# A change to a kernel

A Trainium2 kernel in raw Bass. Each change is traced through the code before it is run; then its result is given, and at the end why.

## The inputs

From the reference program:

~~~python
D_MODEL = 1024
BATCH = 1
SEQ = 1024
DEPTH = 1
ATT_HEADS = 8
HEAD_DIM = 64
D_ATT = ATT_HEADS * HEAD_DIM
Q_BLOCK = 128
ATT_SCALE = HEAD_DIM ** -0.5
FORGET_BIAS_MEAN = 2.0
D_CONV = 256
CONV_WIDTH = 31
POOL_WINDOWS = (2, 4, 8, 16)
N_POOL = len(POOL_WINDOWS)
POOL_GROUP = 64
D_POOL = N_POOL * POOL_GROUP
D_MIX = D_ATT + D_CONV + D_POOL
D_IN = 3 * D_ATT + ATT_HEADS + 2 * D_CONV + D_POOL
D_FF = 2816
FFN_CONV_WIDTH = 3
EPS = 1e-6
NEG = -1e30
DEPTH_2 = 2
CHUNK = 64
N_A_LAYERS = DEPTH_2 // 2
N_B_LAYERS = DEPTH_2 - N_A_LAYERS
RET_HEADS = 8
RET_QK_DIM = D_MODEL // RET_HEADS
RET_V_DIM = 2 * RET_QK_DIM
RET_QK_WIDTH = RET_HEADS * RET_QK_DIM
RET_WIDTH = RET_HEADS * RET_V_DIM
RET_IN_WIDTH = 2 * RET_QK_WIDTH + 2 * RET_WIDTH
DIFF_HEADS = 8
DIFF_HEAD_DIM = D_MODEL // (2 * DIFF_HEADS)
DIFF_V_DIM = 2 * DIFF_HEAD_DIM
DIFF_QK_WIDTH = DIFF_HEADS * 2 * DIFF_HEAD_DIM
DIFF_WIDTH = DIFF_HEADS * DIFF_V_DIM
DIFF_IN_WIDTH = DIFF_QK_WIDTH + DIFF_WIDTH
def setup_inputs(seed=0):
    out = dict(first_inputs(seed))
    for name, value in second_inputs(seed + 1).items():
        if name != "x":
            out[name + "_2"] = value
    return out
def setup_inputs(seed=0):
    import zlib
    import numpy as np
    out = dict(_drawn_inputs(seed))
    spreads = {}
    factors = {'q_norm_g': 7.245,
     'k_norm_g': 6.254,
     'conv_ln_g': 4.063,
     'conv_ln_b': 3.712,
     'post_norm_2': 2.973,
     'kv_norm_2': 3.611,
     'lam_q2_2': 24.224,
     'lam_k2_2': 200.0,
     'sub_norm_b_2': 105.061,
     'lam_k1_2': 3.436}
    for name, (base, spread) in spreads.items():
        noise = np.random.default_rng([zlib.crc32(name.encode()), seed]).standard_normal(out[name].shape)
        drawn = base * np.exp(spread * noise) if base else spread * noise
        out[name] = __import__('jax').numpy.asarray(drawn.astype(out[name].dtype))
    for name, factor in factors.items():
        out[name] = (out[name] * factor).astype(out[name].dtype)
    return out
~~~

## The kernel

This version passes the check below. Parts that the changes do not touch are left out, as marked.

~~~python
from contextlib import ExitStack
import math
import numpy as np
import concourse.bass as bass
from concourse import mybir
from concourse.alu_op_type import AluOpType as ALU
F32 = mybir.dt.float32
F32R = mybir.dt.float32r
BF16 = mybir.dt.bfloat16
ACT = mybir.ActivationFunctionType
AX = mybir.AxisListType.X
P = 128
S = 1024
D = 1024
KT = D // P
# ... lines 16 to 22 left out
FF_TILES = 22
RET_HEADS = 8
DIFF_HEADS = 8
LAMBDA_INIT = 0.8 - 0.6 * math.exp(-0.3 * 1)
UNIT = 2048
# ... lines 28 to 44 left out
U_MIX = 0
# ... lines 46 to 48 left out
UP_FIRST = 4
# ... lines 50 to 54 left out
U_RET = U_DOWN + DOWN_UNITS
U_DIFF = U_RET + 4 * RET_HEADS
U_WOB = U_DIFF + 2 * DIFF_HEADS
U_WOA = U_RET + 4 * (RET_HEADS - 1)
NU = U_WOB + 8
def build(nc, io, counts, stop=None):
    made = {"pe": {}, "act": {}, "dve": {}}
    with ExitStack() as ctx:
# ... lines 63 to 70 left out
        K = 1024
        A = at("A", [P, KT, S], F32, 0)
        HH = at("HH", [P, KT, S], F32R, 32 * K)
        HL = at("HL", [P, KT, S], F32R, 64 * K)
        XR = at("XR", [P, KT, S], F32, 32 * K)
        RAW = at("RAW", [P, UNIT], F32, 96 * K)
        rbx = at("rbx", [P, S], F32, 104 * K)
        WH = [at(f"WH{n}", [P, UNIT], F32R, (112 + 8 * n) * K) for n in range(2)]
        WL = [at(f"WL{n}", [P, UNIT], F32R, (128 + 8 * n) * K) for n in range(2)]
# ... lines 80 to 99 left out
        def work(name, shape, dt, off):
            return at(name, shape, dt, W0 + off)
        def ps(name, cols):
            return ctx.enter_context(nc.psum_tensor(name, [P, cols], F32))
        PB = [ps("PB0", 1024), ps("PB1", 1024)]
# ... lines 105 to 107 left out
        def sem(name):
            return ctx.enter_context(nc.semaphore(name))
# ... lines 110 to 117 stand in the diff
        x_in = [sem(f"x_in{n}") for n in range(KT)]
        con_in = sem("con_in")
        tabs = sem("tabs")
        spilled = sem("spilled")
        reloaded = sem("reloaded")
        w_in = [sem(f"w_in{n}") for n in range(KT // 2)]
        x_again = [sem(f"x_again{n}") for n in range(4)]
        stored = sem("stored")
        conv_taps = sem("conv_taps")
        pooled = sem("pooled")
        swapped = sem("swapped")
# ... lines 129 to 132 left out
        summed = sem("summed")
        x_out = [sem(f"x_out{n}") for n in range(4)]
        x_back = sem("x_back")
        u_out = [sem("u_out0"), sem("u_out1")]
# ... lines 137 to 141 left out
        def p_(name, n=0, m=None):
            a, k = PAR[name]
            return par[:, a + n:a + n + (k - n if m is None else m)]
# ... lines 145 to 168 left out
            def mark(self, name):
                assert name not in self.names, name
                self.names[name] = len(self.names) + 1
                return 1
        def at_mark(x, other, name, i=None):
            got = counts.get(other, {}).get(x.phase)
            if got is None:
                return 1
            base, per, names = got
            return base + names[name] if i is None else i * per + (base + names[name])
        def done_in(other, phase, name):
            got = counts.get(other, {}).get(phase)
            return got[0] + got[2][name] if got else 1
# ... lines 182 to 191 left out
        def mm3(pe, out, wh, wl, xh, xl, start, stop):
            first = pe.e.matmul(out, wh, xh, start=start, stop=False)
# ... lines 194 to 206 left out
        def dense(pe, out, slot, tile, xh, xl, name, nk=KT, koff=0, kstride=P, toff=1024,
                  woff=0, start=True, stop=True):
            last = None
            for h in range(2):
                for k in range(nk):
# ... lines 212 to 214 left out
                    last, first = mm3(pe, out[:, h * HALF:(h + 1) * HALF],
# ... lines 216 to 225 left out
        def dense_unit(pe, outs, slot, xh, xl, names, order=range(KT), each=None, begun=False, step=None):
            order = list(order)
            for k in order:
                if pe.tiles_of:
                    pe.e.wait_ge(dve_done, tile_ready(pe, k))
                for tile in range(2):
                    for h in range(2):
                        c = tile * 1024 + k * P
                        last, first = mm3(pe, outs[tile][:, h * HALF:(h + 1) * HALF],
# ... lines 235 to 248 left out
        def warm(pe, bank, n, cols=HALF):
# ... lines 250 to 265 left out
        def norm1_pe(pe, ph):
# ... lines 267 to 282 left out
            for k in first_tiles():
                for tile in range(2):
                    for h in range(2):
                        c = tile * 1024 + k * P
                        last, first = mm3(pe, PB[tile][:, h * HALF:(h + 1) * HALF],
# ... lines 288 to 296 left out
        def norm1_act(act, ph):
# ... lines 298 to 300 left out
            for c in range(KT // 2):
                e.wait_ge(w_in[c], 16)
                ins = e.activation(first_chunk(WH[0], c), first_chunk(RAW, c), ACT.Copy)
# ... lines 304 to 318 left out
        def norm1_dve(dve, ph):
# ... lines 320 to 348 left out
            def low(k):
                e.wait_ge(act_done, at_mark(dve, "act", f"hi{k}"))
                e.tensor_tensor(HL[:, k, :], A[:, k, :], HH[:, k, :].bitcast(F32), ALU.subtract).then_inc(
                    dve_done, dve.mark(f"lo{k}"))
# ... lines 353 to 398 left out
        FIRST_BANKS = [PB[m // 2][:, half_of(m % 2)] for m in range(4)] + [TB[0], TB[1], OB[0], OB[1]]
        TOKEN_BANKS = [tuple(PB[0][:, half_of(b)] for b in range(2)), tuple(PB[1][:, half_of(b)] for b in range(2)),
# ... lines 401 to 456 left out
            def store(a, b):
                e.wait_ge(dve_done, at_mark(act, "dve", f"add{b - 1}_0"))
                e.dma_start(io["out"].rearrange("(k p) s -> p k s", p=P)[:, a:b, :],
                            A[:, a:b, half_of(0)]).then_inc(stored, 16)
# ... lines 461 to 569 left out
        OUT_BANKS = [PB[0], PB[1], TBB, OBB] * 2
# ... lines 571 to 605 left out
        def out_dve(dve, ph, u0, add, nth=0):
# ... lines 607 to 784 left out
        DB, AO = OB[1], OB[0]
# ... lines 786 to 825 left out
        def project(pe, part, i, u0, ahead, freed, bank=DB, begun=False):
# ... lines 827 to 993 left out
        def norm_half_act(act, x, h, i, bank=DB):
# ... lines 995 to 1015 left out
        def rope_half_act(act, x, h, i, bank=DB, first=False):
            act.e.wait_ge(pe_done, at_mark(act, "pe", f"D{x}{h}", i))
            act.e.activation(rope_buffers(x, h, i, first)[0], bank[:, :], ACT.Copy).then_inc(act_done, act.mark(f"raw{x}{h}"))
        def rope_half_dve(dve, x, h, i, first=False):
# ... lines 1020 to 1031 left out
        def value_half_act(act, h, i, bank=DB):
# ... lines 1033 to 1379 left out
        def first_norms_act(act):
            e = act.e
            def half(n):
                x, h = FIRST[n]
                e.wait_ge(pe_done, at_mark(act, "pe", f"D{x}{h}"))
                bank = PB["qk".index(x)][:, h * HALF:(h + 1) * HALF]
# ... lines 1386 to 1445 left out
        def taps(dve, js):
            for d in js:
                wd = p_("dw", CONV_W - 1 - d, 1)
                if d == 0:
                    ins = dve.e.tensor_scalar(cacc[:, 0, :], hc[:, 0, :], wd, p_("dwb", 0, 1), ALU.mult, ALU.add)
                else:
                    dve.e.wait_ge(dve_done, done_in("dve", *tap_before[0]))
                    ins = dve.e.scalar_tensor_tensor(cacc[:, 0, d:], hc[:, 0, 0:S - d], wd, cacc[:, 0, d:],
# ... lines 1454 to 1573 left out
        def att_dve(dve, ph):
# ... lines 1575 to 1594 left out
            for g in range(2):
                cols = slice(g * HALF, (g + 1) * HALF)
                dve.e.wait_ge(act_done, at_mark(dve, "act", f"hi{k}_{g}"))
                dve.e.tensor_tensor(HL[:, k, cols], oT[:, cols], HH[:, k, cols].bitcast(F32),
                                    ALU.subtract).then_inc(dve_done, dve.mark(f"lo{k}_0" if g == 0 else f"lo{k}"))
            conv_out_dve(dve)
# ... lines 1601 to 1606 stand in the diff
        XH += [at(f"XH{p}", [P, 4, HALF], F32R, (32 + 8 * (p - 3)) * K) for p in range(3, 7)]
        XL += [at(f"XL{p}", [P, 4, HALF], F32R, (64 + 8 * (p - 3)) * K) for p in range(3, 7)]
        XF += [at(f"XF{p}", [P, 4, HALF], F32, (64 + 8 * (p - 3)) * K) for p in range(3, 7)]
        G0 = work("G0", [P, S], F32, 0)
        V0 = work("V0", [P, S], F32, 4 * K)
        G = at("G", [P, 2, S], F32, 0)
        V = at("V", [P, 2, S], F32, 8 * K)
        m2 = at("m2", [P, 2, HALF], F32, 16 * K)
        qb = at("qb", [P, 2, HALF], F32, 20 * K)
        rb = at("rb", [P, 2, HALF], F32, 24 * K)
        UP_PHASES = ("ffn_up0", "ffn_up", "ffn_up_last")
        UP_LOOPS = (FF_TILES - UP_FIRST) // 2 - 2
        GATE, VAL = (PB[0], TBB), (PB[1], OBB)
        QUARTERS = {"11": (0, 0), "12": (0, 1), "21": (1, 0), "22": (1, 1)}
        PIECES = [("21", ALU.add, "22"), ("11", ALU.add, "12"), ("11", ALU.add, "22"), ("21", ALU.subtract, "11"),
                  ("22",), ("11",), ("12", ALU.subtract, "22")]
# ... lines 1623 to 1629 stand in the diff
        def x_quarter(name):
            k, h = QUARTERS[name]
            return A[:, 4 * k:4 * k + 4, h * HALF:(h + 1) * HALF]
        def piece(part, p):
            return part[p // 4][:, p % 4 * HALF:(p % 4 + 1) * HALF]
        def bank(j, n):
            return ((VAL, 0), (GATE, 1), (GATE, 0), (VAL, 1))[n][0][j][:, half_of(((0, 1, 0, 1))[n])]
        def up_at(other, t, name):
            it = (t - UP_FIRST) // 2
            ph, i = (UP_PHASES[0], 0) if it == 0 else (UP_PHASES[1], it - 1) if it <= UP_LOOPS else (UP_PHASES[2], 0)
            got = counts.get(other, {}).get(ph)
            return got[0] + i * got[1] + got[2][name] if got else 1
# ... lines 1642 to 1647 left out
        def counted(x, i, each, n):
            it = {UP_PHASES[0]: 0, UP_PHASES[1]: 1, UP_PHASES[2]: UP_LOOPS + 1}[x.phase]
            return it * each + n if i is None else i * each + (it * each + n)
# ... lines 1651 to 1666 left out
        def tag(j):
            return f"{j - UP_FIRST + 2}" if j >= UP_FIRST - 2 else f"first{j}"
# ... lines 1669 to 1680 left out
        def up_pe(pe, ph):
            def product(p, j, n, i):
                if j:
                    pe.e.wait_ge(dve_done, at_mark(pe, "dve", f"w{p}_0", i))
                else:
                    pe.e.wait_ge(dve_done, at_prev(pe, "dve", f"w{p}_1", i))
                    if ph == UP_PHASES[0]:
                        pe.e.wait_ge(dve_done, done_in("dve", "ffn_first", f"x{p}"))
                for k in range(4):
                    c = slice(p % 4 * HALF + k * P, p % 4 * HALF + (k + 1) * P)
                    wh, wl = WH[p // 4][:, c], WL[p // 4][:, c]
                    pe.e.matmul(bank(j, n), wh, XH[p][:, k, :], start=p < 4 and k == 0, stop=False, skip_group_check=True)
                    pe.e.matmul(bank(j, n), wh, XL[p][:, k, :], start=False, stop=False, skip_group_check=True)
                    mm = pe.e.matmul(bank(j, n), wl, XH[p][:, k, :], start=False, stop=k == 3, skip_group_check=True)
                mm.then_inc(pe_done, pe.mark(f"M{p}_{j}"))
            def body(i):
                for j in range(2):
                    pe.e.wait_ge(dve_done, at_prev(pe, "dve", f"cv_{j}", i))
                    pe.e.wait_ge(dve_done, at_prev(pe, "dve", f"cg_{j}", i))
                    product(0, j, 0, i)
# ... lines 1701 to 1711 stand in the diff
            if p == 0:
# ... lines 1713 to 1722 stand in the diff
                                XH[p][:, :, :].bitcast(F32), ALU.subtract).then_inc(dve_done, dve.mark(f"x{p}"))
        def piece_high(act, p, j, t):
            source = piece(WLF, p) if len(PIECES[p]) == 3 else raw_quarter(t % 2, PIECES[p][0])
            act.e.activation(piece(WH, p), source, ACT.Copy).then_inc(act_done, act.mark(f"wh{p}_{j}"))
        def piece_low(dve, p, j, t, i):
            dve.e.wait_ge(act_done, at_mark(dve, "act", f"wh{p}_{j}", i))
            source = piece(WLF, p) if len(PIECES[p]) == 3 else raw_quarter(t % 2, PIECES[p][0])
            dve.e.tensor_tensor(piece(WL, p), source, piece(WH, p).bitcast(F32), ALU.subtract).then_inc(
                dve_done, dve.mark(f"w{p}_{j}"))
# ... lines 1732 to 1740 left out
        def up_first_act(act):
# ... lines 1742 to 1746 left out
            def gate_value(j):
# ... lines 1748 to 1752 left out
                e.activation(V0[:, :], VAL[j % 2][:, :], ACT.Copy, scale=tap(act, j, 1, 2, None)).then_inc(
                    act_done, act.mark(f"av_{tag(j)}"))
            def silu(j):
                e.wait_ge(dve_done, at_mark(act, "dve", f"cg_{tag(j)}"))
                e.activation(G0[:, :], G0[:, :], ACT.Silu).then_inc(act_done, act.mark(f"si_{tag(j)}"))
            for p in range(3):
                mix_high(act, p)
            for j in range(3):
                gate_value(j)
                silu(j)
# ... lines 1763 to 1778 stand in the diff
            low_part(dve, U_FFN + 1)
            e.wait_ge(act_done, at_mark(dve, "act", "root"))
            for k in range(KT):
                if k % 2 == 0:
                    e.wait_ge(x_out[k // 2], 16)
                e.scalar_tensor_tensor(A[:, k, :], A[:, k, :], p_("norm2", k, 1), rbx[:, :],
                                       ALU.mult, ALU.mult).then_inc(dve_done, dve.mark(f"t{k}"))
            def scaled(j):
                for x, part in (("g", GATE), ("v", VAL)):
                    e.wait_ge(pe_done, at_mark(dve, "pe", f"{x}{j}"))
                    e.tensor_tensor(part[j % 2][:, :], part[j % 2][:, :], rbx[:, :], ALU.mult).then_inc(
                        dve_done, dve.mark(f"s{x}{j}"))
# ... lines 1791 to 1793 left out
            def product(j):
                e.wait_ge(act_done, at_mark(dve, "act", f"si_{tag(j)}"))
                e.wait_ge(dve_done, at_mark(dve, "dve", f"cv_{tag(j)}"))
                e.tensor_tensor(V0[:, :], G0[:, :], V0[:, :], ALU.mult).then_inc(dve_done, dve.mark(f"mu_{tag(j)}"))
# ... lines 1798 to 1801 left out
            product(0)
            mix_low(dve, 2)
            low_part(dve, U_FFN + 2)
            scaled(1)
            taps_of(1)
            product(1)
            low_part(dve, U_FFN + 3)
# ... lines 1809 to 1826 stand in the diff
        def up_pool(pool, high):
            def mixed(p):
                a, op, b = MIXES[p]
                for k in range(4):
                    ins = pool.tensor_tensor(XF[p][:, k, :], x_quarter(a)[:, k, :], x_quarter(b)[:, k, :], op)
                ins.then_inc(summed, 1)
            pool.wait_ge(dve_done, done_in("dve", "ffn_first", "t7"))
            mixed(2)
            for n in (U_FFN + 2, U_FFN + 3):
                high(n, 0, io["units"][n:n + 1])
            pool.wait_ge(raw_up[0], 16)
# ... lines 1838 to 1844 stand in the diff
            for t in range(UP_FIRST + 1, FF_TILES):
                pool.wait_ge(raw_up[t % 2], 16 * ((t - UP_FIRST) // 2 + 1))
                for p in (0, 1, 2, 3, 6):
                    pool.wait_ge(pe_done, up_at("pe", t - 1, f"M{p}_{(t - 1) % 2}"))
# ... lines 1849 to 1870 stand in the diff
                            tile_high(act, 0, k)
                        down_high(act, 0)
                    e.wait_ge(dve_done, at_mark(act, "dve", f"b4_{j}", i))
                    e.wait_ge(u_out[j], counted(act, i, 16, 8 * UP_FIRST))
                    e.activation(carry[:, 2 * j:2 * j + 1], epsc[:, 0:1], ACT.Copy)
                    e.activation(V[:, j, :], VAL[j][:, :], ACT.Copy, scale=tap(act, j, 1, 2, i)).then_inc(
# ... lines 1877 to 1879 left out
                    e.activation(G[:, j, :], GATE[j][:, :], ACT.Copy, scale=tap(act, j, 0, 2, i)).then_inc(
                        act_done, act.mark(f"ag_{j}"))
                    if build:
                        high(6)
                    e.wait_ge(dve_done, at_mark(act, "dve", f"cg_{j}", i))
                    e.activation(G[:, j, :], G[:, j, :], ACT.Silu).then_inc(act_done, act.mark(f"si_{j}"))
            in_phase(act, ph, body)
        def up_dve(dve, ph):
            e = dve.e
# ... lines 1889 to 1894 stand in the diff
                            piece_low(dve, p, j, j + 1, i)
                        elif p < 4:
# ... lines 1897 to 1918 stand in the diff
                        low(3)
                    combined("b4", 5, "ra", bank(j, 3), bank(j, 1), r, ALU.add)
                    if build:
                        low(5)
                    else:
                        down_low(dve, 0)
                    combined("c11", 6, "u", bank(j, 2), bank(j, 2), q, ALU.add)
# ... lines 1926 to 1932 left out
                    e.wait_ge(dve_done, at_mark(dve, "dve", f"cv_{j}", i))
                    e.tensor_tensor(V[:, j, :], G[:, j, :], V[:, j, :], ALU.mult).then_inc(
                        dve_done, dve.mark(f"mu_{j}"))
            in_phase(dve, ph, body)
        def down_at(part, k):
            off = W0 + (16 + 4 * k) * K if k < 6 else (32 + 4 * (k - 6)) * K
            return at(f"U{part}{k}", [P, HALF], F32R, off + (0 if part == "H" else 2 * K))
# ... lines 1940 to 1946 stand in the diff
        def tile_mark(other, name, h, k):
            if h == 0 and k < 4:
                return done_in(other, UP_PHASES[2], f"{name}{h}_{k}")
            return done_in(other, "ffn_last", f"{name}{h}_{k}")
        def tile_high(act, h, k):
# ... lines 1952 to 1955 left out
            else:
                act.e.wait_ge(pe_done, up_at("pe", FF_TILES - 1, "M2_1" if k < 6 else "M6_1"))
# ... lines 1958 to 1973 left out
        def down_pe(pe):
# ... lines 1975 to 1977 left out
            for n, (h, m, k) in enumerate(DOWN_SEQ):
# ... lines 1979 to 1992 left out
                mm, first = mm3(pe, DOWN_BANKS[m], WH[slot][:, c:c + P], WL[slot][:, c:c + P],
# ... lines 1994 to 2003 left out
        def down_act(act):
            e = act.e
            act.start("ffn_last", "ffn_up_last")
            for u in range(DOWN_UNITS):
# ... lines 2008 to 2011 left out
                if u == 1:
                    e.wait_ge(dve_done, up_at("dve", FF_TILES - 1, "mu_1"))
                    for n in range(2):
                        e.wait_ge(u_out[n], 16 * (FF_TILES // 2))
                    e.dma_start(A[:, :, :], io["xf"].rearrange("(k p) s -> p k s", p=P)).then_inc(x_back, 16)
                if 6 <= u < 12:
# ... lines 2018 to 2025 stand in the diff
                    square(act, 4 + (u - 18) // 2)
            square(act, 6)
            for k in range(KT):
                e.wait_ge(dve_done, at_mark(act, "dve", f"y1_{k}"))
                e.wait_ge(pe_done, at_mark(act, "pe", f"e{k}"))
                e.activation(HH[:, k, :], A[:, k, :], ACT.Copy, scale=p_("pre_a", k, 1)).then_inc(
# ... lines 2032 to 2039 left out
        def down_dve(dve):
# ... lines 2041 to 2048 left out
            for u in range(DOWN_UNITS):
# ... lines 2050 to 2055 left out
                        tile_low(dve, 1, k)
                if u in (5, 11, 16):
                    for m in range(4, 8) if u == 11 else range(4):
# ... lines 2059 to 2066 stand in the diff
            for k in range(3, KT - 1):
                gained_low(dve, k, "pre_a")
            output(1, 7)
            gained_low(dve, KT - 1, "pre_a")
        def ffn_sp(sp):
            def up(t):
                source = io["ups"][t - UP_FIRST] if t < FF_TILES else io["units"][U_DOWN + t - FF_TILES]
                sp.dma_start(RAWS[t % 2][:, :], source).then_inc(raw_up[t % 2], 16)
            def store(t, source, mark):
                sp.wait_ge(dve_done, mark)
                sp.dma_start(io["ub"][t], source).then_inc(u_out[t % 2], 16)
            def tile(n):
# ... lines 2079 to 2083 left out
                if n in (0, FF_TILES - 2):
                    for j in range(2):
                        sp.wait_ge(u_out[j], 16 * (FF_TILES // 2 - (n == 0)))
                sp.dma_start(us_in[n % 8][:, :], io["ub"][k][:, half_of(h)]).then_inc(u_in[n % 8], 16)
            for j in range(UP_FIRST - 1):
                if j == 2:
                    sp.wait_ge(unit_split, U_DOWN)
                    up(UP_FIRST)
                store(j, V0[:, :], done_in("dve", "ffn_first", f"mu_{tag(j)}"))
            sp.wait_ge(dve_done, done_in("dve", "ffn_first", "sv3"))
            up(UP_FIRST + 1)
# ... lines 2095 to 2107 stand in the diff
                        tile(n)
            for u in range(DOWN_UNITS):
                if u + 2 < DOWN_UNITS:
                    sp.wait_ge(unit_split, U_DOWN + u + 1)
# ... lines 2112 to 2122 left out
                    for k in range(8 + 4 * (u - 6), min(12 + 4 * (u - 6), FF_TILES)):
                        tile(FF_TILES + k)
        def gained_low(dve, k, gain):
# ... lines 2126 to 2149 stand in the diff
        kt = work("kt", [P, NB, P], F32, 12 * K)
        tmpr = work("tmpr", [P, S], F32, 12 * K)
# ... lines 2152 to 2159 left out
        BLOCK_BANKS = [OB[0], OB[1], TB[0], TB[1]]
# ... lines 2161 to 2177 left out
        def ret_pe(pe, ph):
# ... lines 2179 to 2194 left out
            def block(b, slot, part):
                tokens = slice(b * P, (b + 1) * P)
                for n in range(4):
                    k, w = 4 * part + n, slice(n * HALF, (n + 1) * HALF)
                    mm, first = mm3(pe, BLOCK_BANKS[b % 4][:, :], HH[:, k, tokens], HL[:, k, tokens],
# ... lines 2200 to 2205 left out
            def out_tile(m, h, slot, i):
                who, name = out_before(m, h, i is None)
                pe.e.wait_ge(act_done if who == "act" else dve_done, at_mark(pe, who, name, i))
                for f in range(2):
                    c = f * 1024 + m * P
                    mm, first = mm3(pe, out_bank(m, h, i is None), WH[slot][:, c:c + P], WL[slot][:, c:c + P],
# ... lines 2212 to 2358 left out
        def ret_end_dve(dve, u0, output):
# ... lines 2360 to 2366 left out
            def low(k, h):
                e.wait_ge(act_done, done_in("act", tiles_in(k, h), f"nh{k}_{h}"))
                e.tensor_tensor(HL[:, k, cols_of(h)], A[:, k, cols_of(h)], HH[:, k, cols_of(h)].bitcast(F32),
                                ALU.subtract).then_inc(dve_done, dve.mark(f"nl{k}_{h}"))
# ... lines 2371 to 2414 left out
            def high(h, i):
                for f in range(2):
                    act.e.wait_ge(pe_done, at_mark(act, "pe", f"ot{f}_{h}", i))
                    e.activation(yH[h][:, f, :], PB[0][:, cols_of(f)], ACT.Copy).then_inc(
                        act_done, act.mark(f"yh{f}_{h}"))
# ... lines 2420 to 2469 left out
        def ret_dve(dve, ph):
# ... lines 2471 to 2473 left out
            def variances(h, i):
                bank, blocks = PB[h], slice(4 * h, 4 * h + 4)
# ... lines 2476 to 2486 left out
            def normed(h, i):
                bank, blocks = PB[h], slice(4 * h, 4 * h + 4)
# ... lines 2489 to 2502 left out
            def low(h, i):
                for f in range(2):
                    dve.e.wait_ge(act_done, at_mark(dve, "act", f"yh{f}_{h}", i))
                    e.tensor_tensor(yL[h][:, f, :], PB[0][:, cols_of(f)], yH[h][:, f, :].bitcast(F32),
                                    ALU.subtract).then_inc(dve_done, dve.mark(f"yl{f}_{h}"))
            def states(first, after, i):
                dve.e.wait_ge(pe_done, at_mark(dve, "pe", f"U{first // 4}", i))
                for c in range(first, after):
                    u = PB[c // 4][:, (c % 4) * 256:(c % 4 + 1) * 256]
                    if c == 0:
                        ins = e.tensor_copy(st[:, 0, :], u)
                    else:
                        dve.e.wait_ge(dve_done, at_mark(dve, "dve", f"st{c}", i))
                        ins = e.scalar_tensor_tensor(st[:, c, :], st[:, c - 1, :], ret(4, i), u, ALU.mult, ALU.add)
# ... lines 2517 to 2654 left out
        def _(sp):
# ... lines 2656 to 2662 left out
            def load(n, m, source):
                sp.wait_ge(unit_split, m * 2 + n)
                sp.dma_start(RAW[:, :], source.rearrange("u p n -> p (u n)")).then_inc(raw_full[n % 2], 16)
# ... lines 2666 to 2671 left out
            def swaps(i, parts):
                for x, h in parts:
                    sp.wait_ge(act_done, at_mark(steps, "act", f"raw{x}{h}", i))
                    raw, turned = rope_buffers(x, h, i, i is None)
                    for a in range(4):
                        b = a ^ 1
                        sp.dma_start(turned[32 * a:32 * a + 32, :], raw[32 * b:32 * b + 32, :]).then_inc(
                            swapped if i is not None else swapped_first[2 * "qk".index(x) + h], 16)
            plain(1, 0)
            with sp.Fori(0, (U_DOWN - 2) // 2) as m:
                plain(2, m)
                plain(3, m)
            ffn_sp(sp)
# ... lines 2685 to 2692 stand in the diff
            swaps(None, (("q", 0), ("k", 0)))
            gained(U_DIFF + 2, 0)
            swaps(None, (("q", 1), ("k", 1)))
            steps.phase = "diff"
            with sp.Fori(0, DIFF_HEADS - 2) as i:
                gained(U_DIFF + 3, i)
                swaps(i, FIRST)
                gained(U_DIFF + 4, i)
# ... lines 2701 to 2705 left out
        def _(pool):
            def high(n, m, source):
                if n >= 2:
                    pool.wait_ge(unit_begun, m * 2 + n)
                pool.dma_start(WH[n % 2][:, :], source.rearrange("u p n -> p (u n)")).then_inc(hi_full[n % 2], 16)
# ... lines 2711 to 2717 left out
            def product(n):
                d, c, a, b = CONV_PIECES[n]
                weight = p_("dw", CONV_W * c + CONV_W - 1 - d, 1)
                if d == 0:
                    pool.wait_ge(dve_done, done_in("dve", "mix", f"hc{c}"))
                    ins = pool.tensor_scalar(cacc[:, c, a:b], hc[:, c, a:b], weight, p_("dwb", c, 1), ALU.mult, ALU.add)
                else:
                    if n >= 4:
                        pool.wait_ge(conv_taps, ended["sum", n - 2])
                    ins = pool.tensor_tensor(prod[:, n % 2, 0:b - a], hc[:, c, a - d:b - d],
                                             weight.to_broadcast([P, b - a]), ALU.mult)
                ins.then_inc(conv_taps, 1)
                ended["product", n] = len(ended) + 1
# ... lines 2731 to 2747 left out
            product(0)
            at_piece = 0
            for n, upto in ((5, 6), (6, 10), (7, 20), (8, 36), (9, 48), (10, 64), (11, 78), (None, len(CONV_PIECES))):
# ... lines 2751 to 2753 left out
                    pool.wait_ge(act_done, done_in("act", "mix", "kept"))
                if n is not None:
# ... lines 2756 to 2762 stand in the diff
                    pool.wait_ge(ffn_sums, k - 1)
                pool.tensor_tensor(sqn[:, 0, :], sqn[:, 0, :], sqn[:, 1 + (k - 1) % 3, :], ALU.add).then_inc(ffn_sums, 1)
            for k in range(1, KT - 1):
                add_square(k)
            for n in (U_RET, U_RET + 1):
                high(n, 0, io["units"][n:n + 1])
            add_square(KT - 1)
            high(U_RET + 2, 0, io["units"][U_RET + 2:U_RET + 3])
            pool.wait_ge(spilled, 16)
# ... lines 2772 to 2779 stand in the diff
            run(U_WOB, NU)
        @block.tensor
# ... lines 2782 to 2884 left out
def lay_out(x):
# ... lines 2886 to 2894 left out
    put("pre_b", tiles(x["pre_norm_2"][1]))
    put("post_a", tiles(x["post_norm_2"][0]))
    put("post_b", tiles(x["post_norm_2"][1]))
    put("kvn", tiles(x["kv_norm_2"]))
# ... lines 2899 to 2909 left out
    units = np.zeros((NU, P, UNIT), np.float32)
# ... lines 2911 to 2956 left out
def program(new, arrays, stop=None):
    counts = {}
    for _ in range(2):
        nc = new("TRN2", target_bir_lowering=False, num_devices=1)
        io = {n: nc.dram_tensor(n, a.shape, F32, kind="ExternalInput").ap() for n, a in arrays.items()}
        io["out"] = nc.dram_tensor("out", (D, HALF), F32, kind="ExternalOutput").ap()
        io["tok"] = nc.dram_tensor("tok", (HALF, D), F32, kind="ExternalOutput").ap()
        io["xf"] = nc.dram_tensor("xf", (D, S), F32, kind="Internal").ap()
        io["ub"] = nc.dram_tensor("ub", (FF_TILES, P, S), F32, kind="Internal").ap()
        io["xs"] = nc.dram_tensor("xs", (D, S), F32, kind="Internal").ap()
        io["gu"] = nc.dram_tensor("gu", (2 * DIFF_HEADS, P, UNIT), F32, kind="Internal").ap()
        counts = build(nc, io, counts, stop)
    return nc
def kernel(**inputs):
# ... lines 2971 to 2974 left out
    par, units, ups = lay_out(x)
# ... lines 2976 to 2980 left out
~~~

## The check

Each version is built for the chip and then run in the instruction-level simulator with its race detector on. The run must end, and the outputs must be finite and agree with the reference within bounds. A version can fail by a data race, a semaphore race, a deadlock, NaN or inf, wrong values, a read of memory that it has not written, or a refusal by the build. The simulator fills memory that was never written with NaN and refuses most reads of bytes that still belong to an earlier tile.

## Change 1, to the kernel above

~~~diff
--- before.py
+++ after.py
@@ -110,8 +110,8 @@
         pe_done, act_done, dve_done = sem("pe_done"), sem("act_done"), sem("dve_done")
         raw_full = [sem("raw_full0"), sem("raw_full1")]
         hi_full = [sem("hi_full0"), sem("hi_full1")]
-        gain_in = [sem("gain_in0"), sem("gain_in1")]
-        gain_out = [sem("gain_out0"), sem("gain_out1")]
+        gain_in = sem("gain_in")
+        gain_out = sem("gain_out")
         unit_split = sem("unit_split")
         unit_begun = sem("unit_begun")
         loaded = sem("loaded")
@@ -1601,6 +1601,7 @@
         RAW1 = at("RAW1", [P, UNIT], F32, 104 * K)
         RAWS = [RAW, RAW1]
         WLF = [at(f"WLF{n}", [P, UNIT], F32, (128 + 8 * n) * K) for n in range(2)]
+        gs = work("gs", [P, UNIT], F32, 0)
         XH = [work(f"XH{p}", [P, 4, HALF], F32R, (8 + 16 * p) * K) for p in range(3)]
         XL = [work(f"XL{p}", [P, 4, HALF], F32R, (16 + 16 * p) * K) for p in range(3)]
         XF = [work(f"XF{p}", [P, 4, HALF], F32, (16 + 16 * p) * K) for p in range(3)]
@@ -1623,7 +1624,7 @@
         MIXES = [("11",), ("22",), ("11", ALU.add, "22"), ("11", ALU.add, "12"), ("21", ALU.subtract, "11"),
                  ("12", ALU.subtract, "22"), ("21", ALU.add, "22")]
         SUM_OF = {0: 1, 1: 2, 2: 3, 3: 4, 6: 5}
-        FIRST_SUMS = {"x2": 1, "p0": 2, "p1": 3, "p2": 4, "p3": 5, "x3": 6, "x4": 7, "x5": 8, "x6": 9, "p6": 10}
+        FIRST_SUMS = {"x2": 1, "p0": 2, "p1": 3, "p2": 4, "p3": 5, "x4": 6, "x6": 7, "p6": 8}
         def raw_quarter(t, name):
             r, c = QUARTERS[name]
             return RAWS[t][:, r * 1024 + c * HALF:r * 1024 + (c + 1) * HALF]
@@ -1701,11 +1702,15 @@
                     product(1, j, 1, i)
                     product(2, j, 2, i)
                     product(3, j, 3, i)
-                    pe.e.wait_ge(act_done, at_mark(pe, "act", f"m2_{j}", i))
+                    first = ph == UP_PHASES[0] and j == 0
+                    pe.e.wait_ge(act_done, done_in("act", "ffn_first", "m2_f") if first
+                                 else at_mark(pe, "act", f"m2_{j}", i))
                     product(4, j, 0, i)
-                    pe.e.wait_ge(dve_done, at_mark(pe, "dve", f"q_{j}", i))
+                    pe.e.wait_ge(dve_done, done_in("dve", "ffn_first", "q_f") if first
+                                 else at_mark(pe, "dve", f"q_{j}", i))
                     product(5, j, 1, i)
-                    pe.e.wait_ge(dve_done, at_mark(pe, "dve", f"r_{j}", i))
+                    pe.e.wait_ge(dve_done, done_in("dve", "ffn_first", "r_f") if first
+                                 else at_mark(pe, "dve", f"r_{j}", i))
                     product(6, j, 2, i)
             in_phase(pe, ph, body)
         def mix_high(act, p):
@@ -1713,10 +1718,16 @@
                 act.e.wait_ge(dve_done, at_mark(act, "dve", "t3"))
             elif p == 1:
                 act.e.wait_ge(dve_done, at_mark(act, "dve", "t7"))
+            elif p in (3, 5):
+                act.e.wait_ge(dve_done, at_mark(act, "dve", f"xs{p}"))
             else:
                 act.e.wait_ge(summed, FIRST_SUMS[f"x{p}"])
             act.e.activation(XH[p][:, :, :], x_quarter(MIXES[p][0]) if p < 2 else XF[p][:, :, :], ACT.Copy).then_inc(
                 act_done, act.mark(f"xh{p}"))
+        def mix_sum(dve, p, name):
+            a, op, b = MIXES[p]
+            dve.e.wait_ge(pe_done, at_mark(dve, "pe", name))
+            dve.e.tensor_tensor(XF[p][:, :, :], x_quarter(a), x_quarter(b), op).then_inc(dve_done, dve.mark(f"xs{p}"))
         def mix_low(dve, p):
             dve.e.wait_ge(act_done, at_mark(dve, "act", f"xh{p}"))
             dve.e.tensor_tensor(XL[p][:, :, :], x_quarter(MIXES[p][0]) if p < 2 else XF[p][:, :, :],
@@ -1763,16 +1774,20 @@
             for p in range(4):
                 e.wait_ge(summed, FIRST_SUMS[f"p{p}"])
                 piece_high(act, p, 1, UP_FIRST)
-            for p in (3, 4, 5):
-                mix_high(act, p)
+            mix_high(act, 3)
+            mix_high(act, 4)
             e.wait_ge(pe_done, at_mark(act, "pe", "v3"))
             for p in (4, 5):
                 piece_high(act, p, 1, UP_FIRST)
+            mix_high(act, 5)
             gate_value(3)
+            e.wait_ge(dve_done, at_mark(act, "dve", "x1"))
+            e.wait_ge(summed, FIRST_SUMS["x6"])
+            e.wait_ge(pe_done, done_in("pe", UP_PHASES[0], "M0_0"))
+            e.activation(m2[:, 0, :], bank(0, 0), ACT.Copy).then_inc(act_done, act.mark("m2_f"))
             mix_high(act, 6)
             e.wait_ge(summed, FIRST_SUMS["p6"])
             piece_high(act, 6, 1, UP_FIRST)
-            silu(3)
         def up_first_dve(dve):
             e = dve.e
             dve.start("ffn_first")
@@ -1809,18 +1824,28 @@
             scaled(2)
             taps_of(2)
             product(2)
+            mix_sum(dve, 3, "h1")
             for p in range(4):
                 piece_low(dve, p, 1, UP_FIRST, None)
+            mix_sum(dve, 5, "h5")
             mix_low(dve, 3)
+            scaled(3)
             mix_low(dve, 4)
-            mix_low(dve, 5)
-            scaled(3)
             for p in (4, 5):
                 piece_low(dve, p, 1, UP_FIRST, None)
+            mix_low(dve, 5)
+            def combined(name, product, before, out, b, op):
+                e.wait_ge(pe_done, done_in("pe", UP_PHASES[0], f"M{product}_0"))
+                if before:
+                    e.wait_ge(dve_done, at_mark(dve, "dve", before))
+                e.tensor_tensor(out, bank(0, product), b, op).then_inc(dve_done, dve.mark(name))
+            e.wait_ge(act_done, at_mark(dve, "act", "m2_f"))
+            combined("q_f", 1, None, qb[:, 0, :], m2[:, 0, :], ALU.add)
+            mix_low(dve, 6)
+            combined("r_f", 2, "q_f", rb[:, 0, :], qb[:, 0, :], ALU.subtract)
+            piece_low(dve, 6, 1, UP_FIRST, None)
+            combined("ra_f", 3, "r_f", rb[:, 0, :], rb[:, 0, :], ALU.add)
             taps_of(3)
-            mix_low(dve, 6)
-            piece_low(dve, 6, 1, UP_FIRST, None)
-            product(3)
         def piece_sum(pool, p, t):
             a, op, b = PIECES[p]
             pool.tensor_tensor(piece(WLF, p), raw_quarter(t % 2, a), raw_quarter(t % 2, b), op).then_inc(summed, 1)
@@ -1838,7 +1863,7 @@
             pool.wait_ge(pe_done, done_in("pe", "ffn_first", "v2"))
             for p in range(4):
                 piece_sum(pool, p, UP_FIRST)
-            for p, name in ((3, "h1"), (4, "h3"), (5, "h5"), (6, "v3")):
+            for p, name in ((4, "h3"), (6, "v3")):
                 pool.wait_ge(pe_done, done_in("pe", "ffn_first", name))
                 mixed(p)
             piece_sum(pool, 6, UP_FIRST)
@@ -1849,22 +1874,34 @@
                     piece_sum(pool, p, t)
         def up_act(act, ph):
             e = act.e
+            def gain_unit(j, i):
+                e.wait_ge(gain_in, counted(act, i, 32, 16 * j))
+                for n in range(2 * KT):
+                    part = gs[:, n * P:(n + 1) * P]
+                    ins = e.activation(part, part, ACT.Copy, scale=p_(("pre_b", "kvn")[n // KT], n % KT, 1))
+                ins.then_inc(act_done, act.mark(f"gain_{j}"))
             def body(i):
                 for j in range(2):
                     build = not (ph == UP_PHASES[2] and j)
+                    first = ph == UP_PHASES[0] and j == 0
                     def high(p):
                         if p in SUM_OF:
-                            e.wait_ge(summed, counted(act, i, 10, 10 + 5 * j + SUM_OF[p]))
+                            e.wait_ge(summed, counted(act, i, 10, FIRST_SUMS["p6"] + 5 * j + SUM_OF[p]))
                         else:
                             e.wait_ge(pe_done, at_mark(act, "pe", f"M{p}_{j}", i))
                         piece_high(act, p, j, j + 1)
-                    if ph == UP_PHASES[0] and j == 0:
-                        e.wait_ge(summed, FIRST_SUMS["x6"])
-                        e.wait_ge(dve_done, done_in("dve", "ffn_first", "x1"))
-                    e.wait_ge(pe_done, at_mark(act, "pe", f"M0_{j}", i))
-                    e.activation(m2[:, j, :], bank(j, 0), ACT.Copy).then_inc(act_done, act.mark(f"m2_{j}"))
+                    if not first:
+                        e.wait_ge(pe_done, at_mark(act, "pe", f"M0_{j}", i))
+                        e.activation(m2[:, j, :], bank(j, 0), ACT.Copy).then_inc(act_done, act.mark(f"m2_{j}"))
                     if build:
-                        for p in range(6):
+                        for p in range(3):
+                            high(p)
+                        if first:
+                            e.wait_ge(dve_done, done_in("dve", "ffn_first", f"cg_{tag(UP_FIRST - 1)}"))
+                            e.activation(G0[:, :], G0[:, :], ACT.Silu).then_inc(act_done, act.mark("si_f"))
+                        else:
+                            gain_unit(j, i)
+                        for p in range(3, 6):
                             high(p)
                     else:
                         for k in range(4):
@@ -1889,6 +1926,7 @@
             def body(i):
                 for j in range(2):
                     build = not (ph == UP_PHASES[2] and j)
+                    first = ph == UP_PHASES[0] and j == 0
                     q, r = qb[:, j, :], rb[:, j, :]
                     def low(p):
                         if build:
@@ -1897,22 +1935,31 @@
                             tile_low(dve, 0, p)
                     def combined(name, product, before, out, a, b, op):
                         e.wait_ge(pe_done, at_mark(dve, "pe", f"M{product}_{j}", i))
-                        if before:
+                        if before and first and before != "u":
+                            e.wait_ge(dve_done, done_in("dve", "ffn_first", f"{before}_f"))
+                        elif before:
                             e.wait_ge(dve_done, at_mark(dve, "dve", f"{before}_{j}", i))
                         e.tensor_tensor(out, a, b, op).then_inc(dve_done, dve.mark(f"{name}_{j}"))
-                    if build:
-                        low(0)
-                    e.wait_ge(act_done, at_mark(dve, "act", f"m2_{j}", i))
-                    combined("q", 1, None, q, bank(j, 1), m2[:, j, :], ALU.add)
-                    if build:
-                        low(1)
-                    combined("r", 2, "q", r, bank(j, 2), q, ALU.subtract)
-                    if build:
-                        low(2)
-                    combined("ra", 3, "r", r, bank(j, 3), r, ALU.add)
-                    low(3 if build else 0)
-                    if not build:
-                        low(1)
+                    if first:
+                        for p in range(4):
+                            low(p)
+                        e.wait_ge(act_done, at_mark(dve, "act", "si_f"))
+                        e.wait_ge(dve_done, done_in("dve", "ffn_first", f"cv_{tag(UP_FIRST - 1)}"))
+                        e.tensor_tensor(V0[:, :], G0[:, :], V0[:, :], ALU.mult).then_inc(dve_done, dve.mark("mu_f"))
+                    else:
+                        if build:
+                            low(0)
+                        e.wait_ge(act_done, at_mark(dve, "act", f"m2_{j}", i))
+                        combined("q", 1, None, q, bank(j, 1), m2[:, j, :], ALU.add)
+                        if build:
+                            low(1)
+                        combined("r", 2, "q", r, bank(j, 2), q, ALU.subtract)
+                        if build:
+                            low(2)
+                        combined("ra", 3, "r", r, bank(j, 3), r, ALU.add)
+                        low(3 if build else 0)
+                        if not build:
+                            low(1)
                     combined("u", 4, "q", q, bank(j, 0), q, ALU.subtract)
                     low(4 if build else 2)
                     if not build:
@@ -1940,7 +1987,6 @@
         UDH = [down_at("H", k) for k in range(FF_TILES)]
         UDL = [down_at("L", k) for k in range(FF_TILES)]
         us_in = [work(f"us_in{n}", [P, HALF], F32, (40 + 2 * n) * K) for n in range(8)]
-        gs = [work("gs0", [P, UNIT], F32, 0), work("gs1", [P, UNIT], F32, 8 * K)]
         sqr = work("sqr", [P, 4, S], F32, 28 * K)
         DOWN_BANKS = [PB[0][:, half_of(0)], PB[0][:, half_of(1)], PB[1][:, half_of(0)], PB[1][:, half_of(1)],
                       TB[0], TB[1], OB[0], OB[1]]
@@ -2018,8 +2064,7 @@
                     for k in range(4 * (u - 6), min(4 * (u - 6) + 4, FF_TILES)):
                         tile_high(act, 1, k)
                 if u == 16:
-                    for n in range(2):
-                        e.wait_ge(gain_out[n], 16 * DIFF_HEADS)
+                    e.wait_ge(gain_out, 32 * DIFF_HEADS)
                     for k in range(4):
                         square(act, k)
                 if u in (18, 20):
@@ -2059,8 +2104,6 @@
                         output(u // 12, m)
                 if u in (17, 19, 20):
                     output(1, {17: 4, 19: 5, 20: 6}[u])
-                if u < 2 * DIFF_HEADS:
-                    gain_unit(dve, u)
             for k in range(3):
                 gained_low(dve, k, "pre_a")
             low_part(dve, U_RET)
@@ -2095,13 +2138,22 @@
             sp.wait_ge(summed, FIRST_SUMS["p6"])
             sp.wait_ge(dve_done, done_in("dve", "ffn_first", "w5_1"))
             up(UP_FIRST + 2)
-            store(UP_FIRST - 1, V0[:, :], done_in("dve", "ffn_first", f"mu_{tag(UP_FIRST - 1)}"))
+            store(UP_FIRST - 1, V0[:, :], done_in("dve", UP_PHASES[0], "mu_f"))
             for t in range(UP_FIRST, FF_TILES):
-                j = t % 2
+                j, r = t % 2, t - UP_FIRST - 1
+                if 0 <= r < 2 * DIFF_HEADS:
+                    sp.wait_ge(act_done, up_at("act", t, f"gain_{j}"))
+                    sp.dma_start(io["gu"][r], gs[:, :]).then_inc(gain_out, 16)
                 if t < FF_TILES - 1:
-                    sp.wait_ge(summed, 10 + 5 * (t + 1 - UP_FIRST))
+                    sp.wait_ge(summed, FIRST_SUMS["p6"] + 5 * (t + 1 - UP_FIRST))
                     sp.wait_ge(dve_done, up_at("dve", t, f"w5_{j}"))
                     up(t + 3)
+                if r + 1 < 2 * DIFF_HEADS:
+                    if t == UP_FIRST:
+                        sp.wait_ge(u_out[(t - 1) % 2], 16 * (t // 2))
+                    else:
+                        sp.wait_ge(gain_out, 16 * (r + 1))
+                    sp.dma_start(gs[:, :], io["units"][U_DIFF + r + 1]).then_inc(gain_in, 16)
                 store(t, V[:, j, :], up_at("dve", t, f"mu_{j}"))
                 if t == FF_TILES - 2:
                     for n in range(12):
@@ -2126,24 +2178,6 @@
             dve.e.wait_ge(act_done, at_mark(dve, "act", f"hi{k}"))
             dve.e.scalar_tensor_tensor(HL[:, k, :], A[:, k, :], p_(gain, k, 1), HH[:, k, :].bitcast(F32),
                                        ALU.mult, ALU.subtract).then_inc(dve_done, dve.mark(f"lo{k}"))
-        def gains_pool(pool):
-            def load(r):
-                pool.dma_start(gs[r % 2][:, :], io["units"][U_DIFF + r]).then_inc(gain_in[r % 2], 16)
-            pool.wait_ge(pe_done, up_at("pe", FF_TILES - 1, "M0_1"))
-            load(0)
-            load(1)
-            for r in range(2 * DIFF_HEADS):
-                pool.wait_ge(dve_done, done_in("dve", "ffn_last", f"gain{r}1"))
-                pool.dma_start(io["gu"][r], gs[r % 2][:, :]).then_inc(gain_out[r % 2], 16)
-                if r + 2 < 2 * DIFF_HEADS:
-                    pool.wait_ge(gain_out[r % 2], 16 * (r // 2 + 1))
-                    load(r + 2)
-        def gain_unit(dve, r):
-            dve.e.wait_ge(gain_in[r % 2], 16 * (r // 2 + 1))
-            for j in range(2):
-                part = gs[r % 2][:, j * 1024:(j + 1) * 1024].rearrange("p (k n) -> p k n", k=KT)
-                dve.e.tensor_tensor(part, part, p_(("pre_b", "kvn")[j]).unsqueeze(2).to_broadcast([P, KT, P]),
-                                    ALU.mult).then_inc(dve_done, dve.mark(f"gain{r}{j}"))
         rq = work("rq", [P, S], F32, 0)
         rk = work("rk", [P, S], F32, 4 * K)
         SM = work("SM", [P, NB, P], F32, 8 * K)
@@ -2685,8 +2719,7 @@
             with sp.Fori(0, (U_DIFF - U_RET) // 2) as m:
                 plain(U_RET, m)
                 plain(U_RET + 1, m)
-            for n in range(2):
-                sp.wait_ge(gain_out[n], 16 * DIFF_HEADS)
+            sp.wait_ge(gain_out, 32 * DIFF_HEADS)
             for n in range(2):
                 gained(U_DIFF + n, 0)
             steps.phase = "diff_first"
@@ -2756,7 +2789,6 @@
                     high(n, 0, io["units"][n:n + 1])
             run(12, U_FFN + 2)
             up_pool(pool, high)
-            gains_pool(pool)
             def add_square(k):
                 pool.wait_ge(act_done, done_in("act", "ffn_last", f"sq{k}"))
                 if k > 1:
@@ -2772,8 +2804,7 @@
             for k in range(KT):
                 pool.memset(A[:, k, :], 0.0).then_inc(cleared, 1)
             run(U_RET + 3, U_DIFF)
-            for n in range(2):
-                pool.wait_ge(gain_out[n], 16 * DIFF_HEADS)
+            pool.wait_ge(gain_out, 32 * DIFF_HEADS)
             with pool.Fori(0, DIFF_HEADS) as m:
                 for u in range(2):
                     high(U_DIFF + u, m, io["gu"][bass.ds(m * 2 + u, 1)])
~~~

### Trace

1. The diff, hunk by hunk:
- Semaphores: `gain_in` and `gain_out` become one each.
- `gs`: one [P, 2048] fp32 buffer at W0+0, 8 KiB, over `G0` (W0+0) and `V0` (W0+4K). The old gs0/gs1 are dropped.
- `FIRST_SUMS` renumbered, ending at p6 = 8.
- `up_pe`: tile 4 (j=0 of `ffn_up0`) waits on `m2_f`, `q_f`, `r_f`.
- `mix_high` 3 and 5 wait on `xs3`, `xs5`; new `mix_sum` on VectorE.
- `up_first_act`: reordered; `m2_f` added; `silu(3)` leaves.
- `up_first_dve`: sums 3 and 5, then `q_f`, `r_f`, `ra_f`; `product(3)` leaves.
- `up_pool`: only mixes 4 and 6 remain after the pieces.
- `up_act`: `gain_unit` on ScalarE, and `si_f`. `up_dve`: `mu_f`, and the first tile skips q, r, ra.
- Down phase, SP, Pool: gains move into the up loop; waits become `gain_out >= 32 * DIFF_HEADS`.

2. Count of `summed`. Pool issues mixed(2) = 1, pieces 0..3 = 2..5, mixed(4) = 6, mixed(6) = 7, piece 6 = 8. The table says x2:1, p0..p3:2..5, x4:6, x6:7, p6:8, so it agrees. For t=5 the sums run 9..13; `counted(act, i, 10, 8 + 5*j + SUM_OF[p])` gives 9..13 at j=0. SP at t=4 waits 8+5 = 13. For t=6 (j=1) the values are 14..18, matching 8+5+1..5. The counts close.

3. Are the HL bytes free when `mix_sum` writes? XF3 is 64K..72K, which is HL k=0,1, and it waits `h1`. XF5 is 80K..88K, HL k=4,5, and it waits `h5`. These are the marks Pool used for the same mixes. XH3 and XH5 are written by ScalarE after `xs3` and `xs5`, which follow those marks. The A operands were written by VectorE as t0..t7; VectorE has already passed `mix_low(2)`, whose `xh2` waits on `summed` 1, itself after `t7`. The read after write is ordered through semaphores, as the Trainium skill's VectorE page asks of a same-engine dependency.

4. Is A dead when `m2_f`, `q_f` and `r_f` write it? m2[:,0] is bytes 16K..18K, A k=4 first half; qb[:,0] is k=5 and rb[:,0] k=6. All lie in quarter 21. Readers of that quarter are mixes 4 and 6 on Pool. ScalarE waits `FIRST_SUMS["x6"]` = 7 before `m2_f`, which covers both. Mixes 0, 1, 3 and 5 also read A: ScalarE waits `x1`, and has waited `xs3` and `xs5` in the mix_high calls. VectorE writes qb after `m2_f`. Later G and V writes of ScalarE on k=0..3 come after the same waits, so no reader is left.

5. Do the engines wait in a ring around tile 4?
- PE M0_0 needs `w0_1`, `x0`, `cv_0`, `cg_0` of tile 2: all earlier on VectorE. M1..M3 need `x1..x3`, `w1_1..w3_1`, all before VectorE's wait for `m2_f`.
- ScalarE reaches `m2_f` after `gate_value(3)`, which needs scaled(3); VectorE does scaled(3) after `mix_low(3)`, whose `xh3` ScalarE issues before its wait on v3. scaled(3) waits only on PE g3 and v3.
- `piece_low` 4 and 5 need wh4_1, wh5_1, issued after v3. `mix_low(5)` needs `xh5`, issued before `gate_value(3)`.
- `q_f` needs M1_0 and `m2_f`. `mix_low(6)` needs `xh6`, right after `m2_f`. `r_f` needs M2_0. `piece_low(6)` needs `summed` 8. `ra_f` needs M3_0. None depends on M4..M6.
- M4_0 needs `m2_f`, M5_0 `q_f`, M6_0 `r_f`, `x6` and `w6_1`. Then `taps_of(3)` gives cv_1 and cg_1, which PE awaits before j=1 writes TBB and OBB.
There is no cycle.

6. PSUM. ScalarE reads bank(0,0) = PB1 half 0 after M0_0, while PE writes PB0 half 1, PB0 half 0 and PB1 half 1. The Trainium skill's PSUM page says two engines on one bank and quadrant collide, other banks do not. PE returns to bank 0 only after `m2_f`, to bank 1 after `q_f`, to bank 2 after `r_f`. `ra_f` reads bank 3, which no product 4..6 writes. Each `combined` has one PSUM input, with the other in SBUF.

7. Names in `up0`. For first, `q_0`, `r_0`, `ra_0`, `m2_0` are never marked. PE's conditional expressions do not evaluate `at_mark` for them. `combined` maps q to `q_f` for u and ra to `ra_f` for b4; c11 uses `u`, which is marked as `u_0`. SP's store(3) uses `done_in("dve", UP_PHASES[0], "mu_f")`, and that mark exists. The ffn_first marks si_1 and mu_1 vanish; no printed wait uses them. `at_prev` and a few lines near it are left out.

8. `mu_f`: VectorE runs low(0..3), then waits `si_f` and `cv_1`. low(3) needs wh3_0, issued by ScalarE after `si_f`, which waits only on `cg_1`. high(0..2) need Pool's t=5 sums: raw from `up(5)`, issued after sv3, and M{p}_0. This closes too. RAW1 lies over rbx, whose last reader sv3 precedes `up(5)`.

9. The gs chain by hand. UP_LOOPS = 7; tiles 4,5 are up0, 6..19 the loop, 20,21 the last.
- t=4: r=-1; SP waits `u_out[1] >= 32` (stores 1 and 3 landed, so V0 and G0 are dead: store 3 followed `mu_f`), loads unit 0, `gain_in` 16.
- t=5: ScalarE waits counted = 16, scales 16 chunks of 128; SP stores gu[0], waits `gain_out` 16, loads unit 1.
- t=6: wait 1*32 = 32; t=13 (it=4, j=1): 4*32+16 = 144, ninth load.
- t=20: 8*32 = 256, sixteenth load, gu[15]; no further load. t=21: r=16, nothing, and build is false.
Only one DMA per semaphore is in flight here, so the Trainium skill's DMA warning about partial increments sharing a semaphore is not met. Total `gain_out` is 256 = 32*8.

10. Could SP's wait for gain at t stall that gain? ScalarE at t needs raw of t+1, from `up(t+1)` at iteration t-2, and the gs load from iteration t-1. V[:, j] at t needs store t-2. All are issued earlier. The scales are right: chunk n uses pre_b for n<8 and kvn after, column n%8, the same arithmetic as the removed [k, n] broadcast. The in-place Copy with a [P,1] scale is a legal ScalarE form.

11. Down phase: the removed VectorE and Pool blocks took with them only waits on gs and M0_1. ScalarE still waits for 256 before the squares, and SP and Pool before reading gu.

12. No fault follows from the printed lines. The riskiest new access is the write of `m2_f` into A while ffn_first still runs; `e.wait_ge(summed, FIRST_SUMS["x6"])` closes it, with `x1` and the `xs` waits. The next riskiest is the gs load over V0, closed by the `u_out` wait for 32. The forecast is a pass, with the unseen `at_prev` uses as the remaining doubt.

Verdict before the run: it passes the check (chance of passing: 82 in 100).

### Result

The version passed the check.

## Why change 1 passed

A near version failed with a data race:

~~~text
RaceCondition: Single-core race (core 0)
READ(V0_156) without proper synchronization with prior op WRITE(V0_156) which is DVE instruction #469, but this READ is only synchronized with DVE instructions through #468.
[cut]
~~~

From that version to this one:

~~~diff
--- before.py
+++ after.py
@@ -1945,4 +1945,5 @@
                             low(p)
                         e.wait_ge(act_done, at_mark(dve, "act", "si_f"))
+                        e.wait_ge(dve_done, done_in("dve", "ffn_first", f"cv_{tag(UP_FIRST - 1)}"))
                         e.tensor_tensor(V0[:, :], G0[:, :], V0[:, :], ALU.mult).then_inc(dve_done, dve.mark("mu_f"))
                     else:
~~~

The break that the near version shows is in the moved product of tile 3, `e.tensor_tensor(V0[:, :], G0[:, :], V0[:, :], ALU.mult)` in `up_dve`. Before the change `product(3)` held it, and that helper waited on both `si_{tag(j)}` and `cv_{tag(j)}`. The new copy must bring both waits.

`si_f` gives only half the ordering. ScalarE raises it after waiting on `cg_{tag(UP_FIRST - 1)}`, so it orders `G0`. The four `low(p)` calls before it wait on ScalarE's `wh` marks, and the printed ones carry nothing about the last write of `V0`. Only `e.wait_ge(dve_done, done_in("dve", "ffn_first", f"cv_{tag(UP_FIRST - 1)}"))` orders that write.

The near version lacks just this line. Its message reports a read of `V0_156` ordered through DVE #468 but not the write, #469. Likely #469 is the `cv_1` write in `taps_of(3)`; the body of `taps_of` is left out.

The rule comes from the message, and the Trainium skill's VectorE page agrees that a same-engine read after write needs a semaphore. That page also measured one intervening VectorE operation removing the stale read, and four stand here; whether a chip would read stale data was not run.

The trace in hindsight. The forecast was right. Step 8 decided it: it names the waits on `si_f` and `cv_1` and notes that `si_f` waits only on `cg_1`, which is what the near version turns on. It used them to rule out a ring, and never said that `cv_1` alone orders `V0`; step 12 ranked the write of `m2_f` into A as riskiest instead.

Steps 5 and 7 rested in part on the left-out `at_prev`. The pass settles for the simulator the doubt that step 12 kept about its uses.

To carry over. When a read-modify-write moves to another phase of the same VectorE stream, list every wait of the helper it left and check that each operand's last writer, one on the same engine included, is still covered by a wait or an explicit drain.
